# A change to a kernel

A Trainium2 kernel in raw Bass. Each change is traced through the code before it is run; then its result is given, and at the end why.

## The inputs

From the reference program:

~~~python
D_MODEL = 1024
BATCH = 1
SEQ = 1024
DEPTH = 2
DEC_BATCH = 8
DEC_SEQ = 16
PAST_LEN = 128
CHUNK = 64
Q_BLOCK = 128
N_MIXERS = 2
N_MLA = (DEPTH + 1) // 2
N_SB = DEPTH // 2
MLA_HEADS = 8
MLA_NOPE = 128
MLA_ROPE = 64
MLA_V = 128
MLA_Q_LORA = 512
MLA_KV_LORA = 256
MLA_IN = MLA_Q_LORA + MLA_KV_LORA + MLA_ROPE
ROPE_THETA = 10000.0
SB_HEADS = 16
SB_HEAD_DIM = 64
SB_WIDTH = SB_HEADS * SB_HEAD_DIM
D_FF = 4 * D_MODEL
EPS = 1e-6
kernel_name = 'hybrid_mla_stickbreaking_streaming_step'
_drawn_inputs = setup_inputs
def setup_inputs(seed: int = 0) -> dict:
    key = jax.random.key(seed)
    ks = jax.random.split(key, 24)
    f32 = jnp.float32
    def w(k, shape, fan_in):
        return jax.random.normal(k, shape, f32) * (fan_in ** -0.5)
    def gain(k, shape):
        return 1.0 + 0.1 * jax.random.normal(k, shape, f32)
    return {
        'x_prompt': jax.random.normal(ks[0], (BATCH, SEQ, D_MODEL), f32),
        'x_sample': jax.random.normal(ks[1], (DEC_BATCH, DEC_SEQ, D_MODEL), f32),
        'cache_mla_ckv': jax.random.normal(ks[2], (N_MLA, DEC_BATCH, PAST_LEN, MLA_KV_LORA), f32),
        'cache_mla_krope': jax.random.normal(ks[3], (N_MLA, DEC_BATCH, PAST_LEN, MLA_ROPE), f32),
        'cache_sb_k': jax.random.normal(ks[4], (N_SB, DEC_BATCH, PAST_LEN, SB_HEADS, SB_HEAD_DIM), f32),
        'cache_sb_v': jax.random.normal(ks[5], (N_SB, DEC_BATCH, PAST_LEN, SB_HEADS, SB_HEAD_DIM), f32),
        'norm_mix': gain(ks[6], (DEPTH, D_MODEL)),
        'norm_mlp': gain(ks[7], (DEPTH, D_MODEL)),
        'norm_final': gain(ks[8], (D_MODEL,)),
        'mla_w_in': w(ks[9], (N_MLA, D_MODEL, MLA_IN), D_MODEL),
        'mla_g_q': gain(ks[10], (N_MLA, MLA_Q_LORA)),
        'mla_w_qb': w(ks[11], (N_MLA, MLA_Q_LORA, MLA_HEADS * (MLA_NOPE + MLA_ROPE)), MLA_Q_LORA),
        'mla_g_kv': gain(ks[12], (N_MLA, MLA_KV_LORA)),
        'mla_w_kvb': w(ks[13], (N_MLA, MLA_KV_LORA, MLA_HEADS * (MLA_NOPE + MLA_V)), MLA_KV_LORA),
        'mla_w_o': w(ks[14], (N_MLA, MLA_HEADS * MLA_V, D_MODEL), MLA_HEADS * MLA_V),
        'sb_w_in': w(ks[15], (N_SB, D_MODEL, 3 * SB_WIDTH), D_MODEL),
        'sb_w_o': w(ks[16], (N_SB, SB_WIDTH, D_MODEL), SB_WIDTH),
        'mlp_w_up': w(ks[17], (DEPTH, D_MODEL, D_FF), D_MODEL),
        'mlp_w_down': w(ks[18], (DEPTH, D_FF, D_MODEL), D_FF),
    }
def setup_inputs(seed=0):
    import zlib
    import numpy as np
    out = dict(_drawn_inputs(seed))
    spreads = {}
    factors = {'mla_g_q': 3.319}
    for name, (base, spread) in spreads.items():
        noise = np.random.default_rng([zlib.crc32(name.encode()), seed]).standard_normal(out[name].shape)
        drawn = base * np.exp(spread * noise) if base else spread * noise
        out[name] = __import__('jax').numpy.asarray(drawn.astype(out[name].dtype))
    for name, factor in factors.items():
        out[name] = (out[name] * factor).astype(out[name].dtype)
    return out
~~~

## The kernel

This version passes the check below. Parts that the changes do not touch are left out, as marked.

~~~python
from contextlib import ExitStack
import numpy as np
import concourse.bass as bass
from concourse import mybir
F32 = mybir.dt.float32
F32R = mybir.dt.float32r
BF16 = mybir.dt.bfloat16
ACT = mybir.ActivationFunctionType
ALU = mybir.AluOpType
AX = mybir.AxisListType
P = 128
D_MODEL = 1024
# ... lines 13 to 15 left out
NPT = SEQ // P
NT = NPT + 1
# ... lines 18 to 44 left out
        self.sem, self.credit = nc.alloc_semaphore(name), credit
# ... lines 46 to 428 left out
    chunks, at = [], first
# ... lines 430 to 432 left out
        at = end
# ... lines 434 to 439 left out
    return sum(len(transpose_tasks(m)) for m in range(n))
STEPS = 2 * NPT
# ... lines 442 to 452 left out
def mla_attention_stage(nc, io, scratch, raw, q_rope_out, o_out):
# ... lines 454 to 459 left out
    with nc.cleanup_on_exit(), ExitStack() as ctx:
# ... lines 461 to 479 left out
        def signal(name, credit=0):
            return Signal(nc, name, credit)
# ... lines 482 to 505 left out
            def load_weights(i):
                load_raw_weights(sp, io, raw, i, wq_in.sem, wkv_in.sem)
# ... lines 508 to 619 left out
        def _(dve):
# ... lines 621 to 626 left out
            def project_lo(i, n):
# ... lines 628 to 631 left out
                if n < Q_TASKS:
                    a, c = n // 3, n % 3
                    out, hi, src = (*(x[:, a, c * 384:(c + 1) * 384] for x in qn[::-1]), ps[:, 0:384])
                elif n < Q_TASKS + K_TASKS:
                    a, c = (n - Q_TASKS) // 2, (n - Q_TASKS) % 2
                    out, hi, src = (*(x[:, a, c * 512:(c + 1) * 512] for x in kn[::-1]), ps)
                else:
                    t = 2 * (n - Q_TASKS - K_TASKS)
                    out, hi, src = (*(x[:, t:t + 2, :] for x in v[::-1]),
# ... lines 641 to 647 left out
            def body(i, last):
# ... lines 649 to 664 left out
                def transposed_lo(n):
                    g, at = n // 2, (n % 2) * P
                    for j, task in enumerate(transpose_tasks(n)):
                        m = tasks_before(n) + j
                        t_hi.wait(dve, T_TASKS * i + m + 1)
                        s0 = task[0][1]
# ... lines 671 to 795 left out
def mla_sample_stage(nc, io, scratch, w_four, raw, w_o, mla_out, stored):
    assert (PAST + DEC_SEQ - 1) // CHUNK <= PAST // CHUNK
    with nc.cleanup_on_exit(), ExitStack() as ctx:
        def sb(name, shape, dt=F32):
            return ctx.enter_context(nc.sbuf_tensor(name, shape, dt))
        def signal(name, credit=0):
            return Signal(nc, name, credit)
# ... lines 803 to 809 left out
        for u in range(KT):
            hi = sb(f"c_wo{u}h", [P, D_MODEL], F32R)
            with nc.sbuf_tensor(f"c_wo{u}r", [P, D_MODEL], F32) as part:
# ... lines 813 to 1024 left out
PAIRS_FF = D_FF // (2 * P)
KIB = 1024
U_STORED = ("A11", "A22", "A12", "S1", "S2", "S3", "S4")
OPERANDS_UP = ("A11", "A12", "A21", "A22", "S1", "S2", "S3", "S4")
TOKEN_OPERANDS = ("A11", "S2", "S3", "S1", "A12", "S4", "A22")
WEIGHT_OPERANDS = ("B11", "T2", "T3", "T1", "B21", "B22", "B12", "T4")
HALF_TOK = SEQ // 2
QUARTER = NPT // 2
def tokens_split(nc, ctx, name):
    hi = ctx.enter_context(nc.sbuf_tensor(f"{name}_h", [P, KT, TOK], F32R))
# ... lines 1035 to 1037 left out
def output_and_mlp_stage(nc, io, scratch, layer, w_o, loaded, made, load_x, tokens, next_gain, prompt_out, sample_out):
    final = layer == 1
    HALVES = 2
    O_PIECES = ((0, 1), (1, 3), (3, 4), (4, 6), (6, 8), (8, 9))
    X_PIECES = ((0, 2), (2, 4), (4, 6), (6, 8))
    CHUNKS = PAIRS_FF // 2
    x, name = io["x"], f"m{layer}"
    x_at = io["x_at"]
    h_at = x_at + 36 * KIB
    w_at = h_at + 72 * KIB
    r_at = w_at + 64 * KIB
    raw0_at = r_at + 22 * KIB
    with nc.cleanup_on_exit(), ExitStack() as ctx:
        def place(n, shape, at, dt=F32):
            return nc.alloc_sbuf_tensor_at(f"{name}_{n}", shape, dt, offset=at)
# ... lines 1053 to 1056 left out
        def signal(n, credit=0):
            return Signal(nc, f"{name}_{n}", credit)
# ... lines 1059 to 1068 left out
        stat_2 = place("stat2", [P, NT, 3], r_at + 34 * KIB + 128)
# ... lines 1070 to 1089 left out
        u_st = [place(f"u{i}", [P, HALF_TOK], r_at + 2 * KIB * i) for i in range(4)]
        u_st += [place("u4", [P, HALF_TOK], x_at + 32 * KIB), place("u5", [P, HALF_TOK], x_at + 34 * KIB),
                 place("u6", [P, HALF_TOK], r_at + 12 * KIB)]
# ... lines 1093 to 1103 stand in the diff
        tok_slots = [halves(f"uop{i}", shape, at) for i, at in enumerate(
            (h_at + 8 * KIB, d_w + 16 * KIB, d_w, d_w + 8 * KIB))]
        wt_slots = [halves(f"wop{i}", shape, at) for i, at in enumerate(
            (h_at + 16 * KIB, h_at + 24 * KIB, d_w + 24 * KIB, d_w + 32 * KIB))]
        wt_slot = dict(B11=0, T2=1, T3=2, T1=3, B21=1, B22=2, B12=3)
        wt_op = {n: wt_slots[i][0] for n, i in wt_slot.items()}
        wt_op["T4"] = [place("T4wh", shape, r_at + 30 * KIB, F32R), place("T4wl", shape, r_at + 16 * KIB, F32R)]
# ... lines 1111 to 1119 stand in the diff
        x_in = [signal(f"x{n}") for n in range(len(X_PIECES) + 1)] if load_x else []
        w_in, o_in = {k: signal(f"w{k}") for k in range(max(len(loaded), len(made)), KT)}, [signal(f"o{g}") for g in range(len(O_PIECES))]
        o_first, gain_in = signal("o0b"), signal("gain")
# ... lines 1123 to 1125 left out
        x_out = [signal(f"xout{t}") for t in range(NT)]
# ... lines 1127 to 1131 left out
        up_hi, up_lo = signal("uphi"), signal("uplo")
        up_summed = signal("upsum")
        prod, parted, joined = signal("prod"), signal("part"), signal("join")
# ... lines 1135 to 1152 stand in the diff
        def place_of(t):
            if t < QUARTER:
                return h1, h1_raw, slice(t * P, (t + 1) * P)
# ... lines 1156 to 1165 left out
        def up_done(p, n):
            return UP_STEPS * p + UP_DONE[n]
# ... lines 1168 to 1172 left out
        U_SUMS = (("S1", 3, 3, 1, ALU.add), ("S2", 4, 3, 0, ALU.subtract), ("S3", 5, 1, 4, ALU.subtract),
                  ("S4", 6, 2, 4, ALU.subtract))
        def u_sum_at(p, n):
            return 4 * p + int(n[1])
        def weight_sum_at(c, n):
# ... lines 1178 to 1184 stand in the diff
            raw = wt_raw[c % 2]
            return {"B11": raw["11"], "T2": raw["11"], "T4": raw["11"], "B12": raw["12"], "B21": raw["21"],
                    "B22": raw["22"], "T1": sum_t1, "T3": sum_t3}[n]
# ... lines 1188 to 1192 left out
        def up_source(n, p):
            raw = up_raw[p % 2]
            return {"A11": raw[:, 0:4, 0:P], "A12": raw[:, 4:8, 0:P], "A21": raw[:, 0:4, P:2 * P],
                    "A22": raw[:, 4:8, P:2 * P]}[n] if n[0] == "A" else up_sum[n][:]
# ... lines 1197 to 1202 stand in the diff
            return bank[:, (2, 6)[i % 2] + b, :].rearrange("p (k c) -> p k c", k=4)
        def down_at(c, n):
            return D_STEPS * c + DOWN_DONE[n]
# ... lines 1206 to 1219 stand in the diff
            def load_w_o(k):
                sp.dma_start(w_o_raw[k], w_o[k * P:(k + 1) * P, :]).then_inc(w_in[k].sem, 16)
            def load_outputs(g):
# ... lines 1223 to 1235 left out
                if g == 0:
                    for part_k, sem in enumerate((o_in[0].sem, o_first.sem)):
# ... lines 1238 to 1243 left out
            def load_rows(n):
                tiles = slice(*X_PIECES[n])
# ... lines 1246 to 1285 left out
            def load_tokens(c, n):
                raw, arrived, _ = token_raw(c, n)
                sp.dma_start(raw[:], scratch["u"][U_STORED.index(n), 2 * c:2 * c + 2].rearrange(
                    "j p t -> p j t")).then_inc(arrived, 16)
            def load_sample_tokens(c):
                for i in range(2):
                    sp.dma_start(f32(tok8[c % 2][i][:]).rearrange("p (j x) t -> p j x t", j=2),
                                 scratch["us"][i, 2 * c:2 * c + 2].rearrange("j p x t -> p j x t")).then_inc(
                                     tok8_in[c % 2].sem, 16)
            def load_weights(c, q):
                cols = slice((int(q[1]) - 1) * HALF_TOK, int(q[1]) * HALF_TOK)
                sp.dma_start(wt_raw[c % 2][q][:], w_blocks[c, int(q[0]) - 1, :, :, cols]).then_inc(
                    weight_in(c, q)[0], 16)
# ... lines 1299 to 1305 left out
                    sp.wait_ge(up_lo.sem, up_at("A22", p))
# ... lines 1307 to 1315 left out
            sp.wait_ge(up_lo.sem, up_at("A22", LAST - 1))
# ... lines 1317 to 1321 left out
            sp.wait_ge(prod.sem, up_done(LAST, "P2"))
            load_tokens(0, "A11")
            load_tokens(0, "S2")
            store_u(LAST, 0)
# ... lines 1326 to 1365 stand in the diff
                rows = io["sb_w_in"][0].rearrange("(k p) n -> p k n", p=P)
                for j, piece in enumerate(ahead):
                    sp.dma_start(piece[:], rows[:, 2 * j:2 * j + 2, 0:HALF_TOK]).then_inc(next_in.sem, 16)
            for n in WEIGHT_OPERANDS:
                sp.wait_ge(wt_lo[n].sem, CHUNKS)
            sp.dma_start(gain_2[:], next_gain.broadcast_to([P, D_MODEL])).then_inc(gain_2_in.sem, 16)
            if not final:
                sp.wait_ge(next_in.sem, 32)
                return
            for i, t in enumerate(NORM_ORDER):
# ... lines 1376 to 1384 stand in the diff
                g = [a <= t < b for a, b in O_PIECES].index(True)
                parts, raw, cols = place_of(t)
                if t == 0:
# ... lines 1388 to 1431 left out
            def keep_part(p, i):
                src = up_banks(p)[0]
                act.wait_ge(prod.sem, up_done(p, ("P1", "P6", "P7")[i]))
# ... lines 1435 to 1459 left out
            def token_hi(c, n):
                raw, arrived, count = token_raw(c, n)
                act.wait_ge(arrived, count)
                before, j = divmod(7 * c + TOKEN_OPERANDS.index(n) - 4, 7)
                if before >= 0:
                    act.wait_ge(down.sem, down_at(before, DOWN_ORDER[j]))
                elif n != "A11":
                    act.wait_ge(prod.sem, up_done(PAIRS_FF - 1, "P5" if n == "S2" else "P4"))
                act.copy(token_slot(c, n)[0][:], raw[:]).then_inc(tok_hi[n].sem, 1)
            def weight_hi(c, n):
                if n[0] == "T":
                    act.wait_ge(*weight_sum_at(c, n))
                else:
                    act.wait_ge(*weight_in(c, n[1:]))
                freed = dict(B11=(c - 1, "s0"), T2=(c - 1, "s0"), T3=(c - 1, "s1"), T1=(c - 1, "s1"),
                             B21=(c, "P6"), B22=(c, "P7"), B12=(c, "P5"), T4=(c - 1, "P4"))[n]
                if freed[0] >= 0:
                    act.wait_ge(down.sem, down_at(*freed))
                else:
                    act.wait_ge(prod.sem, up_done(PAIRS_FF - 1, dict(B11="P2", T2="P2", T4="P4").get(n, "P3")))
                    if n == "T1":
                        act.wait_ge(us_out.sem, 32 * PAIRS_FF)
                act.copy(wt_op[n][0][:], weight_source(c, n)[:]).then_inc(wt_hi[n].sem, 1)
            for p in range(PAIRS_FF):
# ... lines 1484 to 1498 left out
                if p == 0:
                    for n in ("A21", "A22", "S4"):
                        up_operand_hi(n, 0)
                    for q in range(QUARTER):
                        act.wait_ge(sum34_done.sem, 2 * QUARTER)
# ... lines 1504 to 1509 left out
                act.wait_ge(prod.sem, up_done(p, "s"))
# ... lines 1511 to 1516 left out
                act.wait_ge(prod.sem, up_done(p, "P4"))
                after(act, u_done, 5 * (p - 1) + 4)
                act.activation(relu[:], up_banks(p)[0], ACT.Relu).then_inc(relu_done.sem, 1)
                if more:
                    up_operand_hi("A22", p + 1)
# ... lines 1522 to 1531 stand in the diff
                token_hi(c, "A12")
                weight_hi(c, "T4")
# ... lines 1534 to 1547 left out
            def squares_2(i):
                t = NORM_ORDER[i]
# ... lines 1550 to 1563 stand in the diff
                for b in range(2):
                    act.wait_ge(turned_2.sem, 2 * i + b + 1)
                    if i == 0:
                        act.wait_ge(down.sem, down_at(CHUNKS - 1, "s1"))
# ... lines 1568 to 1575 left out
        def _(pool):
            pool.memset(half[:], -0.5).then_inc(half_set.sem, 1)
            pool.wait_ge(half_set.sem, 1)
            def inverse_rms(t, table, squares_done, mean_done, done):
                pool.wait_ge(squares_done.sem, t + 1)
                pool.tensor_scalar(table[:, t, 1:2], table[:, t, 0:1], 1.0 / D_MODEL, EPS,
                                   ALU.mult, ALU.add).then_inc(mean_done.sem, 1)
# ... lines 1583 to 1606 left out
                        pool.wait_ge(up_summed.sem, 4 * p + i - (1 if n == "S2" else 2))
                    ins = {"S1": ("A21", "A22"), "S2": ("S1", "A11"), "S3": ("A11", "A21"), "S4": ("A12", "S2")}[n]
                    pool.tensor_tensor(up_sum[n][:], up_source(ins[0], p), up_source(ins[1], p),
                                       ALU.add if n == "S1" else ALU.subtract).then_inc(up_summed.sem, 1)
# ... lines 1611 to 1619 left out
            def u_sums(p):
                for n, out, a, b, op in U_SUMS:
                    if n == "S1":
                        pool.wait_ge(u_done.sem, 5 * p + 5)
                    else:
                        pool.wait_ge(u_summed.sem, u_sum_at(p, "S1" if n == "S2" else "S2"))
                        after(pool, u_out[out], 16 * p)
                    pool.tensor_tensor(u_st[out][:], u_st[a][:], u_st[b][:], op).then_inc(u_summed.sem, 1)
            for p in range(PAIRS_FF - 1):
                u_sums(p)
                if p + 2 < PAIRS_FF:
                    up_sums(p + 2, ("S1", "S2", "S3", "S4"))
            def weight_lo(c, n):
# ... lines 1633 to 1643 stand in the diff
                raw = wt_raw[c % 2]
# ... lines 1645 to 1656 stand in the diff
                pool.wait_ge(down.sem, down_at(c, "P6"))
                weight_lo(c, "B21")
                pool.wait_ge(down.sem, down_at(c, "P7"))
                weight_lo(c, "B22")
# ... lines 1661 to 1682 stand in the diff
        def _(dve):
            def add(t, half_d):
# ... lines 1685 to 1687 left out
                dve.tensor_tensor(x[:, t, cols], bank[:, 4 + n % 3, :], x[:, t, cols], ALU.add).then_inc(
# ... lines 1689 to 1753 left out
            def join(p, i):
                alpha, beta, delta, _ = up_banks(p)
                src, kept_part, out, ready, freed = (
                    (beta, 0, 0, "P2", 5 * (p - 1) + 5), (delta, 2, 1, "P7", 5 * (p - 1) + 2),
                    (delta, 1, 0, "P3", 5 * p + 1))[i]
                dve.wait_ge(prod.sem, up_done(p, ready))
                dve.wait_ge(parted.sem, 3 * p + (1, 3, 2)[i])
                after(dve, u_done, freed)
                dve.tensor_tensor(z[out][:], src, part[kept_part][:], ALU.add).then_inc(joined.sem, 1)
            def activate(p, i):
                slot, src = ((0, z[0]), (1, z[1]), (2, relu), (3, z[0]))[i]
# ... lines 1765 to 1769 left out
                if p:
                    dve.wait_ge(u_summed.sem, u_sum_at(p - 1, ("S2", "S3", "S4", "S2")[i]))
                dve.scalar_tensor_tensor(out=u_st[slot][:], in0=src[:], scalar=0.0, in1=src[:], op0=ALU.max,
                                         op1=ALU.mult).then_inc(u_done.sem, 1)
            def sample_lo(p):
                dve.wait_ge(us_hi.sem, p + 1)
                after(dve, us_out, 32 * p)
# ... lines 1777 to 1789 stand in the diff
                after(dve, us_flipped, p)
                dve.tensor_tensor(us[:], relu_s[:], relu_s[:], ALU.mult).then_inc(u_done.sem, 1)
# ... lines 1792 to 1809 left out
            def token_lo(c, n):
                dve.wait_ge(tok_hi[n].sem, c + 1)
                hi, lo = token_slot(c, n)
                dve.tensor_tensor(lo[:], token_raw(c, n)[0][:], f32(hi[:]), ALU.subtract).then_inc(tok_lo[n].sem, 1)
            def weight_lo(c, n):
                dve.wait_ge(wt_hi[n].sem, c + 1)
                dve.tensor_tensor(wt_op[n][1][:], weight_source(c, n)[:], f32(wt_op[n][0][:]), ALU.subtract).then_inc(
                    wt_lo[n].sem, 1)
            def weight_sum(c, n):
                raw = wt_raw[c % 2]
                if n == "T1":
                    dve.wait_ge(*weight_in(c, "11"))
                    dve.wait_ge(*weight_in(c, "22"))
                    after(dve, wt_lo["T1"], c)
                    out, a, b = sum_t1, raw["12"], raw["11"]
                else:
                    dve.wait_ge(*weight_sum_at(c, "T1"))
                    dve.wait_ge(wt_lo["B11"].sem, c + 1)
                    out, a, b = raw["11"], raw["22"], sum_t1
                dve.tensor_tensor(out[:], a[:], b[:], ALU.subtract).then_inc(wt_sum_dve.sem, 1)
            for p in range(PAIRS_FF):
# ... lines 1831 to 1851 left out
                if more:
                    up_operand_lo("S3", p + 1)
                activate(p, 1)
# ... lines 1855 to 1863 stand in the diff
                if more:
                    up_operand_lo("A22", p + 1)
                else:
                    token_lo(0, "A11")
                    weight_sum(0, "T2")
                join(p, 2)
# ... lines 1870 to 1927 stand in the diff
                token_lo(c, "S4")
# ... lines 1929 to 1968 stand in the diff
                for b in range(2):
                    dve.wait_ge(hi_2.sem, 2 * i + b + 1)
                    hi, lo = (y[:, 4 * b:4 * b + 4, t * P:(t + 1) * P] for y in tokens[1])
# ... lines 1972 to 1980 stand in the diff
            if not final:
                next_lo(NT - 1)
# ... lines 1983 to 2120 left out
                    pe.wait_ge(summed.sem, summed_at(CHUNKS - 1, ("P3", "s1")[i]))
# ... lines 2122 to 2150 left out
def load_queries_keys(sp, scratch, operands, p, done):
    q, k, _ = operands
    for a in range(2):
        dims = slice(a * SB_DIM, (a + 1) * SB_DIM)
        for s in range(2):
            rows = slice(s * SB_DIM, (s + 1) * SB_DIM)
            sp.dma_start(f32(q[rows, a, :]), scratch["sb_q"][bass.ds(p, 1), s, dims, 0:SEQ].rearrange(
                "o c t -> (o c) t")).then_inc(done, 16)
            for twice in range(2):
                rows = slice(twice * SB_DIM, (twice + 1) * SB_DIM)
# ... lines 2161 to 2165 left out
def sb_input_stage(nc, io, scratch, h_t, sample, ahead, last_rows):
# ... lines 2167 to 2169 left out
    PAIRS_W = WIDTH // P
    COLS = TOK // 3
# ... lines 2172 to 2185 left out
        kind, _, t = TASKS[n]
        return kind == "q" and t % 3 == 2
    def turned(n):
        kind, _, t = TASKS[n]
        return kind == "k" and t < NPT
    def count(test, n, slot=None):
        return sum(test(m) for m in range(max(n, 0)) if slot is None or m % 3 == slot)
    def halves_stored(m):
        return to_halves(m) or turned(m)
    with nc.cleanup_on_exit(), ExitStack() as ctx:
        def sb(name, shape, dt=F32, stack=ctx):
            return stack.enter_context(nc.sbuf_tensor(name, shape, dt))
        def signal(name, credit=0):
            return Signal(nc, name, credit)
# ... lines 2200 to 2236 left out
        def _(sp):
# ... lines 2238 to 2243 left out
            def store_rows(n):
                kind, g, t = TASKS[n]
                cols = slice((g % 2) * WIDTH, (g % 2 + 1) * WIDTH)
                rows = io[f"new_{'s' if t == NPT else 'p'}_sb_{kind}"][0].rearrange("b s h c -> (b s) (h c)")
# ... lines 2248 to 2251 left out
            def store_halves(n):
                kind, g, t = TASKS[n]
                for s in range(2):
                    src = f32(half_st[n % 3][s][:])
                    if kind == "q":
                        dst = scratch["sb_q"][PAIRS_W * g + t // 3, s, :, (t % 3) * COLS:(t % 3 + 1) * COLS]
                        src = src[:, 0:COLS]
                    else:
                        a = PAIRS_W * (g - 2)
                        dst = scratch["sb_k"][a:a + PAIRS_W, s, :, t * P:(t + 1) * P].rearrange("h p c -> p h c")
                        src = src.rearrange("p (h c) -> p h c", h=PAIRS_W)
# ... lines 2263 to 2390 left out
class SbSchedule:
    PAIRS = SB_HEADS // 2
    PAIR_STEPS = 2 * NPT
    STEPS = 2 * PAIR_STEPS
# ... lines 2395 to 2419 left out
        return sum(len(cls.chunks(m)) for m in range(n))
# ... lines 2421 to 2434 left out
        kind, f = cls.SAMPLE[n % cls.STEPS // 2]
# ... lines 2436 to 2441 left out
    def before(cls, n):
        return sum(len(cls.tasks(m)) for m in range(n))
# ... lines 2444 to 2457 left out
def sb_attention_stage(nc, io, scratch, first_pair, sample, w_o, rows_in, o_out, smp_stored):
    S = SbSchedule
# ... lines 2460 to 2462 left out
    HALF = S.PAIRS // 2
    ROWS = 2 * DEC_SEQ
# ... lines 2465 to 2468 left out
        def signal(name, credit=0):
            return Signal(nc, name, credit)
# ... lines 2471 to 2495 left out
        CHUNKS = S.chunks_before(S.STEPS)
# ... lines 2497 to 2929 left out
def build(nc, io):
    with nc.cleanup_on_exit(), ExitStack() as ctx:
# ... lines 2932 to 2937 left out
        scratch = {
            "qr": nc.dram_tensor("scratch_qr", (HEADS, P, TOK), F32, kind="Internal").ap(),
            "oT": nc.dram_tensor("scratch_oT", (KT, P, TOK), F32, kind="Internal").ap(),
        }
        for name, shape in (("sb_q", (SB_HEADS // 2, 2, P, TOK)), ("sb_k", (SB_HEADS // 2, 2, P, SEQ))):
            scratch[name] = nc.dram_tensor(f"scratch_{name}", shape, F32, kind="Internal").ap()
        for name, shape in (("x", (NT, P, D_MODEL)), ("u", (7, PAIRS_FF, P, HALF_TOK)),
                            ("us", (2, PAIRS_FF, P, 2, P))):
            scratch[name] = nc.dram_tensor(f"scratch_{name}", shape, F32, kind="Internal").ap()
# ... lines 2947 to 3016 left out
~~~

## The check

Each version is built for the chip and then run in the instruction-level simulator with its race detector on. The run must end, and the outputs must be finite and agree with the reference within bounds. A version can fail by a data race, a semaphore race, a deadlock, NaN or inf, wrong values, a read of memory that it has not written, or a refusal by the build. The simulator fills memory that was never written with NaN and refuses most reads of bytes that still belong to an earlier tile.

## Change 1, to the kernel above

~~~diff
--- before.py
+++ after.py
@@ -1093,11 +1093,11 @@
         relu_s, us = (place(n, [P, 2 * P], w_at + 32 * KIB + KIB * i) for i, n in enumerate(("relus", "us")))
         us_st = [place(f"us{n}", [P, 2, P], w_at + 34 * KIB + KIB * i, F32R) for i, n in enumerate("hl")]
         d_w = w_at
-        tok_raw = [place(f"ur{i}", [P, 2, HALF_TOK], h_at + at * KIB) for i, at in enumerate((0, 4, 36, 40, 44, 56))]
+        tok_raw = [place(f"ur{i}", [P, 2, HALF_TOK], h_at + at * KIB) for i, at in enumerate((0, 4, 56, 60))]
         wt_raw = [{q: place(f"wr{q}_{n}", [P, 2, HALF_TOK], at) for q, at in ats} for n, ats in enumerate((
             (("11", raw0_at), ("21", raw0_at + 4 * KIB), ("12", h_at + 48 * KIB), ("22", h_at + 52 * KIB)),
             tuple((q, d_w + 40 * KIB + 4 * KIB * i) for i, q in enumerate(("11", "12", "21", "22")))))]
-        sum_t1, sum_t3 = (place(f"sum{n}", [P, 2, HALF_TOK], h_at + at * KIB) for n, at in (("T1", 32), ("T3", 60)))
+        sum_t1, sum_t3 = (place(f"sum{n}", [P, 2, HALF_TOK], h_at + at * KIB) for n, at in (("T1", 32), ("T3", 36)))
         tok8 = [[place(f"u8{n}{b}", [P, 4, P], h_at + (64 + 4 * b + 2 * i) * KIB, F32R) for i, n in enumerate("hl")]
                 for b in range(2)]
         shape = [P, 2, HALF_TOK]
@@ -1111,9 +1111,11 @@
         total = {"P1": place("Z1", [P, QUARTER, HALF_TOK], d_w + 56 * KIB),
                  "P6": place("Z6", [P, QUARTER, HALF_TOK], r_at), "P7": place("Z7", [P, QUARTER, HALF_TOK], r_at + 8 * KIB)}
         total.update({"P2": x[:, 0:4, 0:512], "P3": x[:, 0:4, 512:1024], "P4": x[:, 4:8, 0:512],
-                      "P5": x[:, 4:8, 512:1024]})
+                      "P5": place("Z5", [P, QUARTER, HALF_TOK], h_at + 40 * KIB), "x22": x[:, 4:8, 512:1024]})
         gain_2 = place("gain2", [P, D_MODEL], d_w + 40 * KIB)
-        yn = [place(f"yn{u}", [P, D_MODEL], d_w + 16 * KIB + 4 * KIB * u) for u in range(2)]
+        yn = [place(f"yn{u}", [P, D_MODEL], at) for u, at in enumerate(
+            [h_at + at * KIB for at in (8, 12, 32, 36)] if final else [d_w + at * KIB for at in (16, 20)])]
+        squares_junk = place("sqjunk", [P, D_MODEL], r_at + 20 * KIB, BF16)
         ahead = [place(f"ahead{j}", [P, 2, HALF_TOK], raw0_at + 4 * KIB * j) for j in range(2)]
         bank = ctx.enter_context(nc.psum_tensor(f"{name}_ps", [P, 8, 512], F32))
         ident = io["ident"]
@@ -1135,18 +1137,17 @@
         relu_done, relus_done, u_done = signal("relu"), signal("relus"), signal("u")
         us_flipped, us_hi, us_lo, us_out = (signal(n) for n in ("usflip", "ushi", "uslo", "usout"))
         u_out = [signal(f"uout{i}") for i in range(7)]
-        tok_in, tok8_in = [signal(f"uin{i}") for i in range(6)], [signal(f"u8in{b}") for b in range(2)]
+        tok_in, tok8_in = [signal(f"uin{i}") for i in range(4)], [signal(f"u8in{b}") for b in range(2)]
         wt_in = [{q: signal(f"win{q}_{b}") for q in ("11", "21", "2")} for b in range(2)]
         tok_hi, tok_lo = ({n: signal(f"u{s}{n}") for n in TOKEN_OPERANDS} for s in ("hi", "lo"))
         wt_hi, wt_lo = ({n: signal(f"w{s}{n}") for n in WEIGHT_OPERANDS} for s in ("hi", "lo"))
         u_summed, wt_sum_dve, wt_sum_pool = signal("usum"), signal("wsum_dve"), signal("wsum_pool")
-        x_back = [signal(f"xb{i}") for i in range(3)]
-        x_set = signal("xset")
+        x_back = [signal(f"xb{i}") for i in range(4)]
         down, summed = signal("down"), signal("acc")
         join_2, join_pool = signal("join2"), signal("joinp")
         squared_2, mean_2, rs_2, normed_2, turned_2 = (signal(n) for n in ("sq2", "mean2", "rs2", "xn2", "xt2"))
         hi_2, lo_2 = signal("hi2"), signal("lo2")
-        gain_2_in, next_in, y_out = signal("gain2"), signal("next_in"), [signal(f"yout{u}") for u in range(2)]
+        gain_2_in, next_in, y_out = signal("gain2"), signal("next_in"), [signal(f"yout{u}") for u in range(len(yn))]
         def after(engine, sig, count):
             if count > 0:
                 engine.wait_ge(sig.sem, count)
@@ -1178,7 +1179,7 @@
             return (wt_sum_pool if n in ("T3", "T4") else wt_sum_dve).sem, 2 * c + 1 + (n in ("T2", "T4"))
         def token_raw(c, n):
             m = 7 * c + TOKEN_OPERANDS.index(n)
-            return tok_raw[m % 6], tok_in[m % 6].sem, 16 * (m // 6 + 1)
+            return tok_raw[m % 4], tok_in[m % 4].sem, 16 * (m // 4 + 1)
         def token_slot(c, n):
             return tok_slots[(7 * c + TOKEN_OPERANDS.index(n)) % 4][0]
         def weight_source(c, n):
@@ -1197,6 +1198,7 @@
         DOWN_DONE = dict(P1=2, P6=4, P7=6, P5=8, P2=10, s0=11, P3=13, s1=14, P4=16)
         D_STEPS = 16
         DOWN_ORDER = ("P1", "P6", "P7", "P5", "P2", "P3", "P4")
+        LAST_ADDED = dict(P1=4, P6=6, P7=8, P5=12, P2=14, s0=15, P3=17, s1=18, P4=20)
         PAIR_HALF = dict(P1=0, P6=2, P7=4, P5=6, P2=8, P3=10, P4=12)
         NORM_ORDER = (0, 1, 2, 3, 8, 4, 5, 6, 7)
         def next_bank(i, b):
@@ -1206,14 +1208,16 @@
         def down_bank(c, n, hp):
             return 2 * ((14 * c + PAIR_HALF[n] + hp) % 3)
         def summed_at(c, n):
-            return 14 * c + (DOWN_DONE[n] if c == CHUNKS - 1 else PAIR_HALF[n] + 2)
+            return 14 * c + (LAST_ADDED[n] if c == CHUNKS - 1 else PAIR_HALF[n] + 2)
+        def emptied_at(c, n, hp):
+            return summed_at(c, n) - (0 if hp else 2 if c == CHUNKS - 1 and n in ("P1", "P5") else 1)
         def down_emptied(c, n, hp):
             m = 14 * c + PAIR_HALF[n] + hp - 3
             if m < 0:
                 return 0
             before, at = divmod(m, 14)
             kind = next(k for k, v in PAIR_HALF.items() if v in (at, at - 1))
-            return summed_at(before, kind) - (at == PAIR_HALF[kind])
+            return emptied_at(before, kind, at - PAIR_HALF[kind])
         block = ctx.enter_context(nc.Block())
         @block.sync
         def _(sp):
@@ -1326,40 +1330,49 @@
             sp.wait_ge(prod.sem, up_done(LAST, "P5"))
             for q in ("12", "22"):
                 load_weights(0, q)
-            load_tokens(0, "S3")
             store_u(LAST, 1)
             store_sample_u(LAST - 1)
             sp.wait_ge(prod.sem, up_done(LAST, "s"))
             load_sample_tokens(0)
-            for i, tiles in enumerate((slice(0, 4), slice(4, 8))):
+            def reload_x(i):
+                tiles, cols = ((slice(0, 4), slice(0, D_MODEL)), (slice(4, 8), slice(0, 512)),
+                               (slice(4, 8), slice(512, D_MODEL)), (slice(8, 9), slice(0, D_MODEL)))[i]
                 for t in range(tiles.start, tiles.stop):
                     sp.wait_ge(x_out[t].sem, 16)
-                sp.dma_start(x[:, tiles, :], scratch["x"][tiles].rearrange("t p d -> p t d")).then_inc(
+                sp.dma_start(x[:, tiles, cols], scratch["x"][tiles, :, cols].rearrange("t p d -> p t d")).then_inc(
                     x_back[i].sem, 16)
+            reload_x(0)
             store_u(LAST, 2)
             sp.wait_ge(prod.sem, up_done(LAST, "P3"))
+            load_tokens(0, "S3")
             load_tokens(0, "S1")
             store_u_sums(LAST)
             store_sample_u(LAST)
-            load_tokens(0, "A12")
-            load_tokens(0, "S4")
+            def load_next_tokens(c, n):
+                before, j = divmod(7 * c + TOKEN_OPERANDS.index(n) - 4, 7)
+                sp.wait_ge(tok_lo[TOKEN_OPERANDS[j]].sem, before + 1)
+                load_tokens(c, n)
+            load_next_tokens(0, "A12")
+            load_next_tokens(0, "S4")
             u_stored(PAIRS_FF)
-            sp.wait_ge(x_out[NPT].sem, 16)
-            sp.dma_start(x[:, NPT, :], scratch["x"][NPT]).then_inc(x_back[2].sem, 16)
-            sp.wait_ge(tok_lo["A11"].sem, 1)
-            load_tokens(0, "A22")
-            for c in range(1, CHUNKS):
-                if c >= 2:
-                    sp.wait_ge(down.sem, down_at(c - 2, "s1"))
-                    for n in WEIGHT_OPERANDS:
-                        sp.wait_ge(wt_lo[n].sem, c - 1)
+            for q in ("11", "12", "22", "21"):
+                load_weights(1, q)
+            load_next_tokens(0, "A22")
+            load_sample_tokens(1)
+            load_next_tokens(1, "A11")
+            for i in range(1, 4):
+                reload_x(i)
+            for n in TOKEN_OPERANDS[1:]:
+                load_next_tokens(1, n)
+            for c in range(2, CHUNKS):
+                sp.wait_ge(down.sem, down_at(c - 2, "s1"))
+                for n in WEIGHT_OPERANDS:
+                    sp.wait_ge(wt_lo[n].sem, c - 1)
                 load_sample_tokens(c)
                 for q in ("11", "12", "21", "22"):
                     load_weights(c, q)
-                for i, n in enumerate(TOKEN_OPERANDS):
-                    before, j = divmod(7 * c + i - 6, 7)
-                    sp.wait_ge(tok_lo[TOKEN_OPERANDS[j]].sem, before + 1)
-                    load_tokens(c, n)
+                for n in TOKEN_OPERANDS:
+                    load_next_tokens(c, n)
             for n in WEIGHT_OPERANDS:
                 sp.wait_ge(wt_lo[n].sem, CHUNKS - 1)
             if not final:
@@ -1376,9 +1389,10 @@
                 sp.wait_ge(normed_2.sem, i + 1)
                 rows = io["y_prompt"][0, t * P:(t + 1) * P, :] if t < NPT else \
                     io["y_sample"].rearrange("b s d -> (b s) d")
-                sp.dma_start(rows, yn[i % 2][:]).then_inc(y_out[i % 2].sem, 16)
-            for u in range(2):
-                sp.wait_ge(y_out[u].sem, 16 * ((NT + 1 - u) // 2))
+                u = i % len(yn)
+                sp.dma_start(rows, yn[u][:]).then_inc(y_out[u].sem, 16)
+            for u in range(len(yn)):
+                sp.wait_ge(y_out[u].sem, 16 * len(range(u, NT, len(yn))))
         @block.scalar
         def _(act):
             def output_hi(t):
@@ -1522,10 +1536,10 @@
                     up_operand_hi("S4", p + 1)
                 else:
                     token_hi(0, "S2")
-                    token_hi(0, "S3")
-            weight_hi(0, "T2")
+                    weight_hi(0, "T2")
             copy_sample(PAIRS_FF - 1)
             weight_hi(0, "T3")
+            token_hi(0, "S3")
             token_hi(0, "S1")
             weight_hi(0, "T1")
             for c in range(CHUNKS):
@@ -1550,14 +1564,9 @@
                 at = summed_at(CHUNKS - 1, "s1" if t == NPT else "P3" if t < QUARTER else "P4")
                 act.wait_ge(summed.sem, at - (t != NPT and t % 4 < 2))
                 if i == 0:
-                    act.wait_ge(join_pool.sem, 2)
-                if i >= 2 and final:
-                    act.wait_ge(y_out[i % 2].sem, 16 * (i // 2))
-                elif i >= 2:
-                    act.wait_ge(turned_2.sem, 2 * (i - 1))
-                elif i == 0:
-                    act.wait_ge(down.sem, down_at(CHUNKS - 1, "P2"))
-                act.activation(yn[i % 2][:], x[:, t, :], ACT.Square,
+                    act.wait_ge(join_pool.sem, 4)
+                after(act, squared_2, i)
+                act.activation(squares_junk[:], x[:, t, :], ACT.Square,
                                accum_out=stat_2[:, i, 0:1]).then_inc(squared_2.sem, 1)
             def next_hi(i):
                 t = NORM_ORDER[i]
@@ -1633,11 +1642,15 @@
                 pool.wait_ge(wt_hi[n].sem, c + 1)
                 pool.tensor_tensor(wt_op[n][1][:], weight_source(c, n)[:], f32(wt_op[n][0][:]), ALU.subtract).then_inc(
                     wt_lo[n].sem, 1)
+            def last_u_sums():
+                pool.wait_ge(u_summed.sem, u_sum_at(PAIRS_FF - 1, "S2"))
+                pool.wait_ge(down.sem, down_at(0, "P1"))
+                for n, out, a, b, op in U_SUMS[2:]:
+                    pool.wait_ge(u_out[out].sem, 16 * (PAIRS_FF - 1))
+                    pool.tensor_tensor(u_st[out][:], u_st[a][:], u_st[b][:], op).then_inc(u_summed.sem, 1)
             def third_sum(c):
                 pool.wait_ge(*weight_in(c, "22"))
                 after(pool, wt_lo["T3"], c)
-                if c == 0:
-                    pool.wait_ge(prod.sem, up_done(PAIRS_FF - 1, "P3"))
                 pool.tensor_tensor(sum_t3[:], wt_raw[c % 2]["22"][:], wt_raw[c % 2]["12"][:],
                                    ALU.subtract).then_inc(wt_sum_pool.sem, 1)
             def fourth_sum(c):
@@ -1645,12 +1658,12 @@
                 pool.wait_ge(*weight_in(c, "21"))
                 pool.wait_ge(wt_lo["T2"].sem, c + 1)
                 pool.tensor_tensor(raw["11"][:], raw["21"][:], raw["11"][:], ALU.subtract).then_inc(wt_sum_pool.sem, 1)
+            def pool_join(out, other, hp):
+                out = total[out][:, 2 * hp:2 * hp + 2, :]
+                pool.tensor_tensor(out, out, total[other][:, 2 * hp:2 * hp + 2, :], ALU.add).then_inc(join_pool.sem, 1)
             weight_lo(0, "B11")
             third_sum(0)
-            pool.wait_ge(x_back[0].sem, 16)
-            pool.wait_ge(x_back[1].sem, 16)
-            pool.tensor_tensor(x[:, 0:4, 512:1024], x[:, 0:4, 512:1024], x[:, 4:8, 512:1024],
-                               ALU.subtract).then_inc(x_set.sem, 1)
+            last_u_sums()
             for c in range(CHUNKS):
                 pool.wait_ge(down.sem, down_at(c, "P1"))
                 fourth_sum(c)
@@ -1661,22 +1674,29 @@
                 if c + 1 < CHUNKS:
                     pool.wait_ge(down.sem, down_at(c, "P5"))
                     third_sum(c + 1)
+                    if c == CHUNKS - 2:
+                        pool.wait_ge(summed.sem, summed_at(c, "P5"))
+                        pool.wait_ge(x_back[2].sem, 16)
+                        pool.wait_ge(down.sem, down_at(c, "P2"))
+                        pool_join("x22", "P5", 0)
                     pool.wait_ge(down.sem, down_at(c, "P3"))
                     pool.wait_ge(tok_hi["S3"].sem, c + 2)
                     hi, lo = token_slot(c + 1, "S3")
                     pool.tensor_tensor(lo[:], token_raw(c + 1, "S3")[0][:], f32(hi[:]), ALU.subtract).then_inc(
                         tok_lo["S3"].sem, 1)
+                    if c == CHUNKS - 2:
+                        pool.wait_ge(down.sem, down_at(c, "P4"))
+                        pool_join("x22", "P5", 1)
                 else:
                     pool.wait_ge(summed.sem, summed_at(c, "P1"))
+                    pool.wait_ge(down.sem, down_at(c, "P5"))
                     for hp in range(2):
-                        out = total["P2"][:, 2 * hp:2 * hp + 2, :]
-                        pool.tensor_tensor(out, out, total["P1"][:, 2 * hp:2 * hp + 2, :], ALU.add).then_inc(
-                            join_pool.sem, 1)
-            pool.wait_ge(join_2.sem, 8)
-            for hp in range(2):
-                out = total["P5"][:, 2 * hp:2 * hp + 2, :]
-                pool.tensor_tensor(out, out, total["P7"][:, 2 * hp:2 * hp + 2, :], ALU.add).then_inc(
-                    join_pool.sem, 1)
+                        pool_join("P2", "P1", hp)
+                    pool.wait_ge(join_2.sem, 8)
+                    pool.wait_ge(summed.sem, summed_at(c, "P5"))
+                    pool.wait_ge(join_pool.sem, 2)
+                    for hp in range(2):
+                        pool_join("x22", "P7", hp)
             for i in range(NT):
                 inverse_rms(i, stat_2, squared_2, mean_2, rs_2)
         @block.vector
@@ -1777,13 +1797,12 @@
                 dve.tensor_tensor(us_st[1][:], up_banks(p)[3][:, 2 * P:4 * P].rearrange("p (j c) -> p j c", j=2),
                                   f32(us_st[0][:]), ALU.subtract).then_inc(us_lo.sem, 1)
             def last_u_sums():
-                for n, out, a, b, op in U_SUMS:
-                    if n == "S1":
-                        dve.wait_ge(u_done.sem, 5 * PAIRS_FF)
-                        dve.wait_ge(u_summed.sem, u_sum_at(PAIRS_FF - 2, "S4"))
-                    else:
-                        dve.wait_ge(u_summed.sem, u_sum_at(PAIRS_FF - 1, "S1" if n == "S2" else "S2"))
-                        dve.wait_ge(u_out[out].sem, 16 * (PAIRS_FF - 1))
+                dve.wait_ge(u_done.sem, 5 * PAIRS_FF)
+                dve.wait_ge(u_summed.sem, u_sum_at(PAIRS_FF - 2, "S4"))
+                for n, out, a, b, op in U_SUMS[:2]:
+                    if n == "S2":
+                        dve.wait_ge(u_summed.sem, u_sum_at(PAIRS_FF - 1, "S1"))
+                    dve.wait_ge(u_out[out].sem, 16 * (PAIRS_FF - 1))
                     dve.tensor_tensor(u_st[out][:], u_st[a][:], u_st[b][:], op).then_inc(u_summed.sem, 1)
             def activate_sample(p):
                 dve.wait_ge(relus_done.sem, p + 1)
@@ -1855,9 +1874,9 @@
                 if more:
                     up_operand_lo("A11", p + 1)
                     up_operand_lo("A12", p + 1)
-                activate_sample(p)
                 if not more:
                     weight_sum(0, "T1")
+                activate_sample(p)
                 if more:
                     up_operand_lo("A21", p + 1)
                 activate(p, 2)
@@ -1870,58 +1889,57 @@
                 activate(p, 3)
                 if more:
                     up_operand_lo("S4", p + 1)
-            def accumulate(c, n, hp):
+            def accumulate(c, n, hp, out=None, since=None, joins=0, joins_pool=0):
                 last = c == CHUNKS - 1
-                dve.wait_ge(down.sem, down_at(c, n) - (c == CHUNKS - 1 and hp == 0))
+                dve.wait_ge(down.sem, down_at(c, n) - (last and hp == 0))
                 src = bank[:, down_bank(c, n, hp):down_bank(c, n, hp) + 2, :]
-                out = total[n][:, 2 * hp:2 * hp + 2, :]
-                if c == 0 and n in ("P1", "P6", "P7"):
-                    if n != "P1":
+                out = out or n
+                total_hp = total[out][:, 2 * hp:2 * hp + 2, :]
+                if c == 0 and n in ("P1", "P6", "P7", "P5"):
+                    if n in ("P6", "P7"):
                         for i in range(7):
                             dve.wait_ge(u_out[i].sem, 16 * PAIRS_FF)
-                    dve.tensor_copy(out, src).then_inc(summed.sem, 1)
+                    dve.tensor_copy(total_hp, src).then_inc(summed.sem, 1)
                     return
                 if c == 0:
-                    dve.wait_ge(x_back[n in ("P4", "P5")].sem, 16)
-                    if n in ("P3", "P5"):
-                        dve.wait_ge(x_set.sem, 1)
-                elif c >= 1:
-                    dve.wait_ge(summed.sem, summed_at(c - 1, n) - 1 + hp)
-                if last and n == "P2":
-                    dve.wait_ge(join_pool.sem, 2)
-                if last and n in ("P6", "P3", "P4"):
-                    dve.wait_ge(join_2.sem, dict(P6=2, P3=6, P4=10)[n])
-                dve.tensor_tensor(out, src, out, ALU.add).then_inc(summed.sem, 1)
+                    dve.wait_ge(x_back[n == "P4"].sem, 16)
+                if since:
+                    dve.wait_ge(summed.sem, since)
+                elif c and not joins_pool:
+                    dve.wait_ge(summed.sem, summed_at(c - 1, out) - 1 + hp)
+                after(dve, join_2, joins)
+                after(dve, join_pool, joins_pool)
+                dve.tensor_tensor(total_hp, src, total_hp, ALU.add).then_inc(summed.sem, 1)
             def accumulate_sample(half_d):
                 dve.wait_ge(down.sem, down_at(CHUNKS - 1, ("s0", "s1")[half_d]))
-                dve.wait_ge(x_back[2].sem, 16)
+                dve.wait_ge(x_back[3].sem, 16)
                 cols = slice(half_d * 512, (half_d + 1) * 512)
                 dve.tensor_tensor(x[:, NPT, cols], bank[:, 6 + half_d, :], x[:, NPT, cols], ALU.add).then_inc(
                     summed.sem, 1)
-            def join_totals(out, other, waits):
+            def join_total(out, other, hp, waits=()):
                 for sig, count in waits:
                     dve.wait_ge(sig.sem, count)
-                for hp in range(2):
-                    tiles = slice(2 * hp, 2 * hp + 2)
-                    dve.tensor_tensor(total[out][:, tiles, :], total[out][:, tiles, :], total[other][:, tiles, :],
-                                      ALU.add).then_inc(join_2.sem, 1)
+                tiles = slice(2 * hp, 2 * hp + 2)
+                dve.tensor_tensor(total[out][:, tiles, :], total[out][:, tiles, :], total[other][:, tiles, :],
+                                  ALU.add).then_inc(join_2.sem, 1)
+            sample_lo(PAIRS_FF - 1)
             token_lo(0, "S2")
             weight_lo(0, "T2")
-            token_lo(0, "S3")
-            sample_lo(PAIRS_FF - 1)
             last_u_sums()
-            for c in range(CHUNKS):
-                last = c == CHUNKS - 1
+            for c in range(CHUNKS - 1):
+                joining = c == CHUNKS - 2
                 def accumulate_both(n):
                     for hp in range(2):
                         accumulate(c, n, hp)
                 accumulate_both("P1")
                 if c == 0:
+                    token_lo(0, "S3")
                     weight_lo(0, "T3")
                 token_lo(c, "A12")
-                if last:
-                    join_totals("P6", "P1", [(summed, summed_at(c, "P1")), (summed, summed_at(c - 1, "P6"))])
-                accumulate_both("P6")
+                if joining:
+                    join_total("P6", "P1", 0, [(summed, summed_at(c, "P1")), (summed, summed_at(c - 1, "P6"))])
+                accumulate(c, "P6", 0, joins=int(joining))
+                accumulate(c, "P6", 1)
                 if c == 0:
                     weight_lo(0, "T1")
                     token_lo(0, "S1")
@@ -1929,40 +1947,66 @@
                 weight_lo(c, "T4")
                 accumulate_both("P7")
                 token_lo(c, "A22")
-                if last:
-                    join_totals("P3", "P6", [(join_2, 2), (summed, summed_at(c, "P6"))])
-                else:
-                    weight_sum(c + 1, "T1")
+                if joining:
+                    join_total("P6", "P1", 1, [(summed, summed_at(c, "P6"))])
                 accumulate_both("P5")
                 weight_lo(c, "B12")
-                if last:
-                    join_totals("P3", "P5", [(summed, summed_at(c, "P5")), (join_2, 4)])
-                else:
-                    token_lo(c + 1, "A11")
+                token_lo(c + 1, "A11")
                 accumulate_both("P2")
-                if last:
-                    join_totals("P7", "P6", [(summed, summed_at(c, "P7"))])
-                    accumulate_sample(0)
-                    join_totals("P4", "P7", [(join_2, 8)])
-                else:
-                    token_lo(c + 1, "S2")
-                    weight_lo(c + 1, "B11")
-                    weight_sum(c + 1, "T2")
-                accumulate_both("P3")
-                if last:
-                    accumulate_sample(1)
-                else:
-                    weight_lo(c + 1, "T2")
-                    weight_lo(c + 1, "T3")
-                    weight_lo(c + 1, "T1")
-                    accumulate_both("P4")
-                    token_lo(c + 1, "S1")
+                weight_sum(c + 1, "T1")
+                token_lo(c + 1, "S2")
+                weight_lo(c + 1, "B11")
+                weight_sum(c + 1, "T2")
+                if joining:
+                    dve.wait_ge(summed.sem, summed_at(c, "P5"))
+                    dve.wait_ge(x_back[0].sem, 16)
+                for hp in range(2):
+                    if joining:
+                        join_total("P3", "P5", hp, [(summed, summed_at(c - 1, "P3"))])
+                    accumulate(c, "P3", hp, joins=(3 + hp) * joining)
+                weight_lo(c + 1, "T2")
+                weight_lo(c + 1, "T3")
+                weight_lo(c + 1, "T1")
+                accumulate_both("P4")
+                token_lo(c + 1, "S1")
+            c = CHUNKS - 1
+            for hp in range(2):
+                accumulate(c, "P1", hp, "P2")
+                accumulate(c, "P1", hp, "P6", joins=2)
+            token_lo(c, "A12")
+            for hp in range(2):
+                accumulate(c, "P6", hp, since=summed_at(c, "P1") - 2 + 2 * hp)
+            token_lo(c, "S4")
+            weight_lo(c, "T4")
+            for hp in range(2):
+                accumulate(c, "P7", hp)
+            token_lo(c, "A22")
+            for hp in range(2):
+                join_total("P3", "P6", hp, [(summed, summed_at(c, "P6"))])
+            for hp in range(2):
+                accumulate(c, "P5", hp, "P3", joins=6)
+                accumulate(c, "P5", hp, "x22", joins_pool=2)
+            weight_lo(c, "B12")
+            for hp in range(2):
+                join_total("P7", "P6", hp, [(summed, summed_at(c, "P7"))])
+            for hp in range(2):
+                accumulate(c, "P2", hp, joins_pool=4)
+            accumulate_sample(0)
+            for hp in range(2):
+                join_total("P4", "P7", hp, [(join_2, 8), (summed, summed_at(c - 1, "P4"))])
+            for hp in range(2):
+                accumulate(c, "P3", hp, since=summed_at(c, "P5") - 3 + 2 * hp)
+            accumulate_sample(1)
             def scale_2(i):
                 t = NORM_ORDER[i]
                 dve.wait_ge(rs_2.sem, i + 1)
                 if i == 0:
                     dve.wait_ge(gain_2_in.sem, 16)
-                dve.scalar_tensor_tensor(out=yn[i % 2][:], in0=x[:, t, :], scalar=stat_2[:, i, 2:3],
+                if final:
+                    after(dve, y_out[i % len(yn)], 16 * (i // len(yn)))
+                elif i >= 2:
+                    dve.wait_ge(turned_2.sem, 2 * (i - 1))
+                dve.scalar_tensor_tensor(out=yn[i % len(yn)][:], in0=x[:, t, :], scalar=stat_2[:, i, 2:3],
                                          in1=gain_2[:], op0=ALU.mult, op1=ALU.mult).then_inc(normed_2.sem, 1)
             def next_lo(i):
                 t = NORM_ORDER[i]
@@ -1972,9 +2016,7 @@
                     dve.tensor_tensor(lo, next_bank(i, b), f32(hi), ALU.subtract).then_inc(lo_2.sem, 1)
             for i in range(NT):
                 if i in (2, 5):
-                    if i == 2:
-                        dve.wait_ge(join_pool.sem, 4)
-                    accumulate(CHUNKS - 1, "P4", int(i == 5))
+                    accumulate(CHUNKS - 1, "P4", int(i == 5), joins=10, joins_pool=6)
                 scale_2(i)
                 if i >= 1 and not final:
                     next_lo(i - 1)
~~~

### Trace

1. Hunks in order.
- `tok_raw` shrinks from six to four buffers (h+0, 4, 56, 60). `sum_t3` moves to h+36.
- `total["P5"]` becomes `Z5` at h+40, with a new key `x22`. `yn` gets four buffers when final, and `squares_junk` is new at r+20.
- `tok_in`, `x_back` and `y_out` are resized; `x_set` is removed. `LAST_ADDED` and `emptied_at` are new.
- SP queue: loads of S3, A12, S4, A22, chunk 1 and the x pieces are reordered.
- ACT: `token_hi(0, "S3")` and `weight_hi(0, "T2")` move; squares go to the junk buffer.
- Pool: takes the last S3 and S4 u sums and the `x22` joins.
- DVE: takes last-chunk sums in a new order, with joins spread over chunks 6 and 7, and a new wait in `scale_2`.

2. Map. `[P, 2, 512]` fp32 is 4 KiB. From h: raw 0–8, token slot 0 8–16, weight slots 16–32, `sum_t1` 32–36, `sum_t3` 36–40, Z5 40–48, raw weights 48–56, raw tokens 56–64, tok8 64–72. The pieces tile without overlap. From r: Z6 0–8, Z7 8–16, T4 low 16–20, junk 20–22 (1024 bf16 = 2 KiB), raw0 22–30, T4 high 30–34, stat2 after that. These are disjoint too.

3. Is h+36 free when Pool writes `sum_t3`, now that the `up_done(..., "P3")` wait is gone? `third_sum(0)` waits for weight_in "22", which SP loads after `up_done(LAST, "P5")`. The old code loaded a raw token into h+36 after that same wait. The `weight_in` wait closes it. h+56 and h+60 are filled by S3 and S1 after `up_done(LAST, "P3")`, the old bound for those addresses. Z5 is first written after the down product P5 of chunk 0, later than the old loads into 40–48.

4. Raw tokens. m=4 (A12) waits for tok_lo of m=0, A11 ≥ 1. m=5 waits for S2. m=6 waits for S3. m=7, the A11 of chunk 1, waits for S1 ≥ 1. m=9 waits for S4. m=13 waits for m=9, S3 ≥ 2, which Pool produces in chunk 0 after down P3. m=55 waits for m=51, S3 ≥ 8, produced in chunk 6. Each low part follows its high part, so both readers are finished. Counts `16*(m//4+1)` match one load per buffer turn.

5. Can the start of the down phase lock? Pool's `last_u_sums` waits for down P1 of chunk 0, and SP's `store_u_sums(LAST)` waits for Pool. P1 needs A11 and B11, both loaded earlier, and Pool's `weight_lo(0, "B11")` comes first. ACT's T1 high part waits for `us_out` 512, issued after `store_u_sums`. P1 does not use T1. DVE waits for `u_out` only at P6, after P1. ACT's T2 high part before `copy_sample` needs DVE's T2 sum, which sits in the p=15 pass before `sample_lo(15)`. No cycle in printed lines.

6. `u_summed`. DVE waits for 60 and makes 61 and 62. Pool waits for 62 and makes 63 and 64. The increments by the two engines are ordered. Pool's reads of u1, u2 and u4 are covered by its wait for 62: that increment is on DVE's write of u4, and DVE passed `u_done` ≥ 80 before 61. The S1 sum is in place in u3 and waits for `u_out` 240, for a store already issued.

7. x pieces. x_back[0] covers tiles 0–3, used by P2 and P3. x_back[1] covers tiles 4–7 left, used by P4 (`n == "P4"` gives 1). x_back[2] covers the right half, awaited by Pool. x_back[3] covers tile 8, reloaded after `u_stored`, as u4 and u5 sit there. DVE's P4 of chunk 0 needs x_back[1], whose SP predecessor waits for S1 low, done at P6. This progresses.

8. `summed`. Chunks 0–6 give 14 each, 98. Chunk 7: P1 makes four (102), P6 104, P7 106, P5 four (110), P2 112, s0 113, P3 115, s1 116, P4 118. The offsets 4, 6, 8, 12, 14, 15, 17, 18, 20 agree. In P1 the increments run P2h0 99, P6h0 100, P2h1 101, P6h1 102. The bank of half 0 is free at 100, and `emptied_at` gives 102−2. For P5 it gives 108, after both reads.

9. `since` values. P6 waits for 100 and 102, exactly the writes into P6's halves. P3 waits for 107 and 109; P5 increments are P3h0 107, x22h0 108, P3h1 109, x22h1 110. Exact.

10. `join_2`. Chunk 6: P6+=P1 makes 1 and 2, P3+=P5 makes 3 and 4. Chunk 7: P3+=P6 5, 6; P7+=P6 7, 8; P4+=P7 9, 10. In chunk 6, P6 half 0 waits for 1, and half 1 is accumulated first, then joined under `summed_at(c, "P6")`. P3 waits for 3 and 4. In chunk 7 the waits are 2, 6, 8 and 10. All match.

11. `join_pool`. x22+=P5 makes 1, 2; P2+=P1 makes 3, 4; x22+=P7 makes 5, 6. DVE's x22 adds wait for 2. Pool's P2 join waits for summed 102, covering DVE's adds, and DVE's P2 waits for 4. Pool's x22 join waits for summed 110, join_2 8 and its own 2. P4 waits for 6. Does that wait lock? The Pool joins precede `inverse_rms`, and join_2 8 comes before DVE's P2. No.

12. Arithmetic. Left upper is P2 + old P1 + last P1. Right upper is P3 + P5 (0–6) + (P1+P6) + last P5. Left lower is P4 + (P1+P6+P7). Right lower is x + P5 (0–6) + last P5 + P7 total. The old subtraction of x22 from x12 cancelled x inside P5's total. Z5 starts with `tensor_copy` and has no x, so dropping `x_set` is right.

13. Norm tail. ACT waits for 114 or 115 and join_pool 4 for tiles 0–3, 116 for the sample, 117 or 118 for 4–7; P4's wait carries join_pool 6. The junk writes are chained by `squared_2`. The removed waits were for `yn`. `scale_2` now waits for `turned_2` ≥ 2(i−1) or `y_out`. With four buffers, i=4 waits for 16 and i=8 for 32. yn's first bytes were token slot 0 (last used by P5) when final, or slot 1 (P2) otherwise, both finished before summed 114. `sum_t1` and `sum_t3` were last read by DVE's own low parts.

14. PSUM at the end: P3 uses banks 0 and 2, P4 banks 4 and 0. The turned tiles use 2–3, free at P3's 115, and 6–7, free at 116. P4 half 1 in bank 0 needs P3 half 0, 114. No overlap.

15. `squares_junk` is bf16, but `accum_out` is the fp32 stat column; only the discarded output is narrow, and it is in SBUF. ScalarE computes in fp32.

16. Weighing. No fault was found. The riskiest new access is the x22 half shared by Pool and DVE; it is closed by `joins_pool=2` and by Pool's wait for `summed_at(c, "P5")`. Residual risk lies in the left-out PE and ACT order around the slots. The forecast is a pass.

Verdict before the run: it passes the check (chance of passing: 85 in 100).

### Result

The version passed the check. It also gave the right result on a Trainium2 chip.

## Why change 1 passed

A near version failed with a data race:

~~~text
RaceCondition: Single-core race (core 0)
WRITE(m1_yn0_22087) without proper synchronization with prior op READ(m1_yn0_22087) that updates m1_yout0 to 16, but this WRITE only waited on m1_yout0 >= 0 since its last clear or decrement (32 increments before that are not counted). The prior op is SDMA packets on HWDGE queue of SP (qSPDynamicHW) engines 0,1,2,3,4,5,6,7,8,9,10,11,12,13,14,15 (#1023 on engine 0).
[cut]
~~~

From that version to this one:

~~~diff
--- before.py
+++ after.py
@@ -2003,5 +2003,9 @@
                 if i == 0:
                     dve.wait_ge(gain_2_in.sem, 16)
-                dve.scalar_tensor_tensor(out=yn[i % 2][:], in0=x[:, t, :], scalar=stat_2[:, i, 2:3],
+                if final:
+                    after(dve, y_out[i % len(yn)], 16 * (i // len(yn)))
+                elif i >= 2:
+                    dve.wait_ge(turned_2.sem, 2 * (i - 1))
+                dve.scalar_tensor_tensor(out=yn[i % len(yn)][:], in0=x[:, t, :], scalar=stat_2[:, i, 2:3],
                                          in1=gain_2[:], op0=ALU.mult, op1=ALU.mult).then_inc(normed_2.sem, 1)
             def next_lo(i):
~~~

The easiest place to break is the reuse of `yn`. The old `squares_2` wrote its squares into `yn[i % 2]` and waited for `y_out` or `turned_2` first. In the final layer `scale_2` was protected only through that chain, by way of `squared_2` and `rs_2`. This change sends the squares to `squares_junk` and drops those waits, so in the final layer `rs_2` no longer shows that the previous reader of `yn` is done.

The new line `after(dve, y_out[i % len(yn)], 16 * (i // len(yn)))` restores the protection in the final layer. The write at `i == 4` waits for 16, and the one at `i == 8` for 32, on `y_out[0]`. In the other layer `turned_2` is awaited at `2 * (i - 1)`.

The near version lacks both waits and writes `yn[i % 2]`. Its message reports a write to `m1_yn0` against the store that raises `m1_yout0` to 16, with a wait of only 0. The pair is likely the write at `i == 2` against the store at `i == 0`. That version's SP code stores from `yn[i % len(yn)]`, so buffers 2 and 3 would be sent unwritten; that was not run to.

The rule comes from the code and the message, and the DMA page agrees: only the full 16 shows that the transfer is complete.

The trace in hindsight. The forecast was right. Step 13 decided it: it listed the removed waits as those for `yn` and closed the reuse with 16 at i=4 and 32 at i=8, which the recount confirms. Step 16 named the `x22` half as riskiest instead; the near run points to `yn`.

Step 5 is false in "DVE waits for `u_out` only at P6": `last_u_sums` on DVE already waits for 16 * 15 = 240 before P1, as step 6 says; the wait at P6 is the one for 256. The conclusion of no deadlock stands.

The counts of `summed` (118), `join_2` (10) and `join_pool` (6) recount correctly. The pass settles the residual doubt about the left-out PE and ACT order.

To carry over. When a scratch write is moved off a shared buffer and its waits go with it, check whether a later writer of that buffer relied on those waits, and that its own wait names the same buffer index and the full DMA count.
